# A change to a kernel

A Trainium2 kernel in raw Bass. Each change is traced through the code before it is run; then its result is given, and at the end why.

## The inputs

From the reference program:

~~~python
D_MODEL = 1024
BATCH = 1
SEQ = 256
DEPTH = 1
EPS = 1e-6
GDN_HEADS = 4
GDN_DK = 128
GDN_DV = 128
CONV_K = 4
CHUNK = 64
SWA_HEADS = 8
SWA_DH = 64
DILATED_BRANCHES = ((128, 1), (512, 4), (2048, 16))
SWA_BLOCK = 128
REL_BUCKETS = 32
REL_MAX_DIST = 2048
N_EXPERTS = 32
TOP_K = 4
D_FF = D_MODEL
SWIGLU_LIMIT = 7.0
SWIGLU_ALPHA = 1.702
MOE_BLOCK = 256
IN_WIDTHS = (GDN_HEADS * GDN_DK, GDN_HEADS * GDN_DK, GDN_HEADS * GDN_DV, GDN_HEADS * GDN_DV,
             GDN_HEADS, GDN_HEADS, SWA_HEADS * SWA_DH, SWA_HEADS * SWA_DH, SWA_HEADS * SWA_DH)
IN_DIM = sum(IN_WIDTHS)
CONV_DIM = 2 * GDN_HEADS * GDN_DK + GDN_HEADS * GDN_DV
MIX_WIDTH = GDN_HEADS * GDN_DV + SWA_HEADS * SWA_DH
kernel_name = 'hymba_gdn_dilated_swa_moe'
_drawn_inputs = setup_inputs
def setup_inputs(seed: int = 0) -> dict:
    key = jax.random.key(seed)
    ks = jax.random.split(key, 18)
    f32 = jnp.float32
    L = DEPTH
    nrm = jax.random.normal
    dt = jnp.exp(jax.random.uniform(ks[5], (L, GDN_HEADS), f32, math.log(1e-3), math.log(1e-1)))
    return {
        'x': nrm(ks[0], (BATCH, SEQ, D_MODEL), f32),
        'norm1_w': 1.0 + 0.05 * nrm(ks[1], (L, D_MODEL), f32),
        'w_in': nrm(ks[2], (L, D_MODEL, IN_DIM), f32) * D_MODEL ** -0.5,
        'conv_w': nrm(ks[3], (L, CONV_K, CONV_DIM), f32) * CONV_K ** -0.5,
        'a_log': jnp.log(jax.random.uniform(ks[4], (L, GDN_HEADS), f32, 1.0, 16.0)),
        'dt_bias': dt + jnp.log(-jnp.expm1(-dt)),
        'gdn_norm_w': 1.0 + 0.05 * nrm(ks[6], (L, GDN_DV), f32),
        'q_norm_w': 1.0 + 0.05 * nrm(ks[7], (L, SWA_DH), f32),
        'k_norm_w': 1.0 + 0.05 * nrm(ks[8], (L, SWA_DH), f32),
        'rel_bias': 0.5 * nrm(ks[9], (REL_BUCKETS, SWA_HEADS), f32),
        'w_out': nrm(ks[10], (L, MIX_WIDTH, D_MODEL), f32) * MIX_WIDTH ** -0.5,
        'norm2_w': 1.0 + 0.05 * nrm(ks[11], (L, D_MODEL), f32),
        'w_router': nrm(ks[12], (L, D_MODEL, N_EXPERTS), f32) * D_MODEL ** -0.5,
        'b_router': 0.01 * nrm(ks[13], (L, N_EXPERTS), f32),
        'w_gate_up': nrm(ks[14], (L, N_EXPERTS, D_MODEL, 2 * D_FF), f32) * D_MODEL ** -0.5,
        'b_gate_up': 0.01 * nrm(ks[15], (L, N_EXPERTS, 2 * D_FF), f32),
        'w_down': nrm(ks[16], (L, N_EXPERTS, D_FF, D_MODEL), f32) * D_FF ** -0.5,
        'b_down': 0.01 * nrm(ks[17], (L, N_EXPERTS, D_MODEL), f32),
    }
def setup_inputs(seed=0):
    import zlib
    import numpy as np
    out = dict(_drawn_inputs(seed))
    spreads = {}
    factors = {'k_norm_w': 4.171, 'b_gate_up': 8.0, 'b_down': 8.0}
    for name, (base, spread) in spreads.items():
        noise = np.random.default_rng([zlib.crc32(name.encode()), seed]).standard_normal(out[name].shape)
        drawn = base * np.exp(spread * noise) if base else spread * noise
        out[name] = __import__('jax').numpy.asarray(drawn.astype(out[name].dtype))
    for name, factor in factors.items():
        out[name] = (out[name] * factor).astype(out[name].dtype)
    return out
~~~

## The kernel

This version passes the check below. Parts that the changes do not touch are left out, as marked.

~~~python
import math
from contextlib import ExitStack
import concourse.bass as bass
import numpy as np
from concourse import mybir
ALU = mybir.AluOpType
ACT = mybir.ActivationFunctionType
AX_X = mybir.AxisListType.X
F32 = mybir.dt.float32
I32 = mybir.dt.int32
U32 = mybir.dt.uint32
P = 128
EPS = 1e-6
HG, DK = 4, 128
# ... lines 15 to 70 left out
def z_bank(user):
    return LATE_UNITS[user] if user in LATE_UNITS else 5 + RING.index(user) % 3
class Tally:
    def __init__(self, eng, sem):
        self.eng, self.sem, self.n = eng, sem, 0
    def mark(self, ins):
        ins.then_inc(self.sem, 1)
        self.n += 1
    def step(self, ins):
        self.mark(ins)
        self.eng.wait_ge(self.sem, self.n)
def hybrid_layer(nc, x, norm1_w, w_in, conv_w, a_log, dt_bias, gdn_norm_w, q_norm_w, k_norm_w,
                 rel_bias, w_out, norm2_w, w_router, b_router, w_gate_up, b_gate_up, w_down,
                 b_down, dist_table, out):
    S, D = x.shape[1], x.shape[2]
    T = S // P
    KT = D // P
# ... lines 88 to 90 left out
    MAXB = N_EXP + (S * TOP_K - N_EXP) // SLOTS + 1
    assert T == 2 and D == 1024 and w_in.shape[2] == C_SWA + 3 * HS * DH
    NB_MAX = MAXB - 1
    TW = S + P
    with ExitStack() as ctx:
        def sb(name, shape, dt=F32):
            return ctx.enter_context(nc.sbuf_tensor(name, shape, dt))
        def sem(name):
            return ctx.enter_context(nc.semaphore(name))
        SLOT = 2048
        ZPAD, ZSWA, MATS = 12 * (S + 4), 3 * T * 512, 6 * 512
        store = sb("store", [P, 4 * SLOT + ZPAD + ZSWA + MATS + 12 * SLOT])
        REST = 4 * SLOT + ZPAD + ZSWA + MATS
        END = REST + 8 * SLOT
        SIDE = END + 2 * SLOT
        assert ZPAD + ZSWA + MATS >= 4 * SLOT + 1024
        flow = sb("flow", [P, T * D + 2 * SLOT + T * D + 12 * S])
        hx = flow[:, 0:T * D].rearrange("p (t d) -> p t d", t=T)
        extra = flow[:, T * D:T * D + 2 * SLOT]
        arena = flow[:, T * D + 2 * SLOT:2 * T * D + 2 * SLOT]
        arena1 = arena.rearrange("p (t d) -> p t d", t=T)
        arena2 = store[:, END:END + KT * S].rearrange("p (k s) -> p k s", k=KT)
        zswa = store[:, 4 * SLOT + ZPAD:4 * SLOT + ZPAD + ZSWA].rearrange("p (u n) -> p u n", n=512)
        qkT = sb("qkT", [P, 2, HS // 2, S])
        zpad = store[:, 4 * SLOT:4 * SLOT + ZPAD].rearrange("p (c s) -> p c s", c=12)
        conv = flow[:, 2 * T * D + 2 * SLOT:].rearrange("p (c s) -> p c s", c=12)
        bias = store[:, SIDE:SIDE + SLOT].rearrange("p (h s) -> p h s", h=HS)
        gate = store[:, SIDE + SLOT:SIDE + SLOT + D].rearrange("p (t n) -> p t n", t=T)
        sc = store[:, SIDE + SLOT + D:SIDE + 2 * SLOT].rearrange("p (g n) -> p g n", g=2)
        pt = extra[:, 0:D].rearrange("p (g n) -> p g n", g=2)
        mats = store[:, REST - MATS:REST].rearrange("p (m n) -> p m n", n=512)
        ident = sb("ident", [P, P])
        ones = sb("ones", [P, P])
# ... lines 124 to 131 left out
        wba = gate[:, 0, S:S + KT * N_EXP].rearrange("p (k n) -> p k n", k=KT)
# ... lines 133 to 136 left out
        nrows = rows_sel[0:2 * KT, :]
        w12 = sb("w12", [P, 2 * KT])
        w2p = sb("w2p", [P, KT])
        nrm = sb("nrm", [P, 8, 32])
        rel = sb("rel", [REL_BUCKETS + 1, HS])
        parity = sb("parity", [1, MAXB], I32)
# ... lines 143 to 151 stand in the diff
        ug = arena1[:, 0, :].rearrange("p (t n) -> p t n", t=T)
        a1m = arena.rearrange("p (m n) -> p m n", n=512)
        zpm = store[:, 4 * SLOT:4 * SLOT + 6 * 512].rearrange("p (m n) -> p m n", n=512)
        MAT = [dict(N=mats[:, 3 * t + 0], L=mats[:, 3 * t + 1], A=mats[:, 3 * t + 2],
                    D=zpm[:, 3 * t + 0], E=zpm[:, 3 * t + 1], F=zpm[:, 3 * t + 2],
# ... lines 157 to 161 left out
        wout = store[:, REST + 4 * SLOT:REST + 8 * SLOT].rearrange("p (k n) -> p k n", n=D)
        bgu = store[:, REST - 512:REST]
        cv = flow[:, 2 * T * D + 2 * SLOT:].rearrange("p (m n) -> p m n", n=512)
# ... lines 165 to 167 left out
        actT_last, SGT_last, yb_last = pad, xgT[:, 0:S], sg
        yb = qk[:, 0]
        wr = yb[:, 0:KT * N_EXP].rearrange("p (k e) -> p k e", e=N_EXP)
        bdn = store[:, REST - 1024:REST - 512]
        SGT = qk[:, 1, 0:S]
        SEL = [qk[:, 1, S:S + P], rows_sel[:]]
        chosen = SEL
        oh_cur = qk[:, 1, S + T * SLOTS:S + T * SLOTS + SLOTS]
# ... lines 176 to 179 left out
        tables = store[0:N_EXP, REST - 1024:REST - 512]
# ... lines 181 to 192 left out
        rmT = r3[0:N_EXP, S:2 * S].rearrange("e (t n) -> e t n", t=T)
# ... lines 194 to 199 left out
        bank = [ctx.enter_context(nc.psum_tensor(f"bank{i}", [P, 512], F32)) for i in range(8)]
        swa_s = [bank[5], bank[6]]
        fd_dram = nc.dram_tensor("bias_by_distance", [HS, P, TW], F32, kind="Internal").ap()
        ld_x = [sem(f"ld_x{t}") for t in range(T)]
        ld_nrows, ld_w2p, ld_ba, ld_small, ld_rel = (
            sem(n) for n in ("ld_nrows", "ld_w2p", "ld_ba", "ld_small", "ld_rel"))
        ld_win = [sem(f"ld_win{i}") for i in range(4)]
        ld_first = sem("ld_first")
        ld_wout, ld_wr, ld_moe = sem("ld_wout"), sem("ld_wr"), sem("ld_moe")
        ld_tile = [sem(f"ld_tile{i}") for i in range(6)]
        ld_extra, ld_side = sem("ld_extra"), sem("ld_side")
        ld_end = [sem(f"ld_end{i}") for i in range(len(END_PIECES))]
        st_dist, ld_bias, st_out = sem("st_dist"), sem("ld_bias"), sem("st_out")
# ... lines 213 to 219 stand in the diff
        dec_dve, dec_act, g_ready, ug_ready = sem("dec_dve"), sem("dec_act"), sem("g_ready"), sem("ug_ready")
        gc_psum, gcrow_psum, gap_ready, e_ready = (
            sem(n) for n in ("gc_psum", "gcrow_psum", "gap_ready", "e_ready"))
        swa_sq, swa_ss, swa_root, swa_normed = sem("swa_sq"), sem("swa_ss"), sem("swa_root"), sem("swa_normed")
        qkT_psum = sem("qkT_psum")
# ... lines 225 to 253 left out
        CONV_AT = {1: 4, 2: 6, 3: 0, 4: 2, 5: 8, 6: 10}
# ... lines 255 to 257 left out
        def slot_at(slot, odd=0):
            if slot < 4:
                return slot * SLOT + odd * 4 * SLOT
            if slot < 8:
                return REST + (slot - 4) * SLOT + odd * 8 * SLOT
            return REST + (slot - 4) * SLOT
        def piece(j):
            at = slot_at(2 * (j % 4))
            return store[:, at:at + 2 * SLOT].rearrange("p (k n) -> p k n", n=512)
        def heads(ap, h=HG):
            return ap.rearrange("p (h n) -> p h n", h=h)
        def wide(cols, n):
            return cols.unsqueeze(2).to_broadcast([cols.shape[0], cols.shape[1], n])
        def each_head(mask):
            return mask.unsqueeze(1).to_broadcast([P, HG, P])
# ... lines 273 to 282 left out
        def tile_dst(tile, odd=0):
            return store[:, bass.ds(slot_at(2 * tile, odd), 2 * SLOT)]
# ... lines 285 to 287 left out
        def half_dst(half, odd):
            return store[:, bass.ds(slot_at(4 * half, odd), 4 * SLOT)]
        side = tile_dst(3, 1)
        @block.sync
        def _(sp):
            sp.dma_start(hx[:, 0, :], x[0, 0:P, :]).then_inc(ld_x[0], 16)
            sp.dma_start(hx[:, 1, :], x[0, P:2 * P, :]).then_inc(ld_x[1], 16)
            c0 = PIECES[0]
            sp.dma_start(piece(0)[:, 0:4], win[:, 0:4, c0:c0 + 512]).then_inc(ld_first, 16)
            sp.dma_start(piece(0)[:, 4:], win[:, 4:, c0:c0 + 512]).then_inc(ld_win[0], 16)
            sp.wait_ge(consts, 1)
# ... lines 299 to 301 left out
            for j, c0 in enumerate(PIECES):
                if j == 0:
                    continue
                if j >= 4:
                    sp.wait_ge(z_psum, 2 * (j - 4) + 3)
                sp.dma_start(piece(j), win[:, :, c0:c0 + 512]).then_inc(ld_win[j % 4], 16)
                if j == 3:
                    sp.wait_ge(dist_ready, 1)
                    sp.dma_start(fd_dram, fdist.unsqueeze(1).to_broadcast([HS, P, TW])).then_inc(st_dist, 16)
                if j == 4:
                    sp.wait_ge(st_dist, 16)
                    sp.dma_start(bias[:], bass.AP(fd_dram.tensor, S - 1 - P, [[TW - 1, P], [P * TW, HS], [1, S]])
                                 ).then_inc(ld_bias, 16)
                    sp.dma_start(wout, w_out[0].rearrange("(k p) n -> p k n", p=P)).then_inc(ld_wout, 16)
            for i in (3, 0, 1, 2):
                sp.wait_ge(z_psum, 2 * (3 if i == 3 else 4 + i) + 3)
                sp.dma_start(tile_dst(i), expert_tile(slice(0, 1), i)).then_inc(ld_tile[i], 16)
            sp.wait_ge(ld_tile[2], 16)
            sp.dma_start(tile_dst(2, 1), expert_tile(slice(1, 2), 2)).then_inc(ld_tile[2], 16)
            sp.dma_start(extra[:, D:], expert_tile(slice(1, 2), 4)[:, D:]).then_inc(ld_extra, 16)
# ... lines 322 to 326 left out
            sp.dma_start(side[:, 0:SLOT], expert_tile(slice(1, 2), 3)[:, 0:SLOT]).then_inc(ld_side, 16)
            sp.wait_ge(o_psum, 6)
            sp.wait_ge(gdn_dve, DVE_DONE[1, 12])
            sp.dma_start(tile_dst(1, 1), expert_tile(slice(1, 2), 1)).then_inc(ld_tile[1], 16)
# ... lines 331 to 333 left out
            for c in range(2):
                rows = slice(2 * N_EXP + N_EXP * c, 3 * N_EXP + N_EXP * c)
# ... lines 336 to 338 left out
            sp.dma_start(side[:, SLOT:], expert_tile(slice(1, 2), 3)[:, SLOT:]).then_inc(ld_tile[3], 16)
            sp.wait_ge(gdn_psum, PE_DONE[1, 13])
            sp.dma_start(tile_dst(0, 1), expert_tile(slice(1, 2), 0)).then_inc(ld_tile[0], 16)
            sp.dma_start(extra[:, 0:D], expert_tile(slice(1, 2), 4)[:, 0:D]).then_inc(ld_extra, 16)
            sp.wait_ge(w_used, 1)
            sp.dma_start(tile_dst(5), expert_tile(slice(0, 1), 5)).then_inc(ld_tile[5], 16)
            sp.wait_ge(h_psum, 2 * T)
            sp.dma_start(tile_dst(4), expert_tile(slice(0, 1), 4)).then_inc(ld_tile[4], 16)
# ... lines 347 to 352 left out
            def load_rows(m):
                for i in range(4):
                    sp.wait_ge(wgu_used, 4 * m + i - 3)
                    sp.wait_ge(ld_tile[i], 16 * m + 16)
                    sp.dma_start(tile_dst(i, (m + 1) % 2), expert_tile(slice(m + 1, m + 2), i)).then_inc(ld_tile[i], 16)
            def load_early():
                load_rows(1)
                sp.wait_ge(wdn_used, 1)
                sp.dma_start(tile_dst(4), expert_tile(slice(2, 3), 4)).then_inc(ld_tile[4], 16)
                sp.wait_ge(wdn_used, 2)
                sp.dma_start(tile_dst(5), expert_tile(slice(1, 2), 5)).then_inc(ld_tile[5], 16)
                load_rows(2)
                sp.wait_ge(wdn_used, 3)
                sp.dma_start(extra[:], expert_tile(slice(2, 3), 5)).then_inc(ld_extra, 16)
                sp.wait_ge(wdn_used, 4)
                sp.dma_start(tile_dst(5), expert_tile(slice(3, 4), 5)).then_inc(ld_tile[5], 16)
                load_rows(3)
                sp.wait_ge(wdn_used, 5)
                sp.dma_start(tile_dst(4), expert_tile(slice(3, 4), 4)).then_inc(ld_tile[4], 16)
# ... lines 372 to 388 left out
            sp.wait_ge(consts, 20)
# ... lines 390 to 410 left out
            dst, src = [tile_dst(i, odd) for i in range(2)], [expert_tile(bass.ds(e_last, 1), 4 + i) for i in range(2)]
            sp.wait_ge(wgu_used, 4 * three_less + 6)
            for i, f in enumerate(END_PIECES):
                half, last = f // 4, (END_PIECES + (KT,))[i + 1] - f
                c = slice(f % 4 * D, (f % 4 + last) * D)
                sp.dma_start(dst[half][:, c], src[half][:, c]).then_inc(ld_end[i], 16)
            for t in range(T):
                sp.wait_ge(out_left, t + 1)
                sp.dma_start(out[0, t * P:(t + 1) * P, 0:512], hx[:, t, 0:512]).then_inc(st_out, 16)
# ... lines 420 to 422 left out
        def _(pool):
            c = Tally(pool, consts)
            c.mark(pool.memset(wba[:], 0.0))
            c.mark(pool.memset(ones[:], 1.0))
            c.mark(pool.memset(ident[:], 0.0))
# ... lines 428 to 432 left out
            c.mark(pool.affine_select(ident[:], ident[:], [[-1, P]], ALU.not_equal, 1.0, base=0,
                                      channel_multiplier=1))
            c.mark(pool.memset(zpad[:, :, 0:CONV_K - 1], 0.0))
            c.mark(pool.affine_select(ucum[:], ones[:], [[1, P]], ALU.is_ge, 0.0, base=0,
                                      channel_multiplier=-1))
            c.mark(pool.affine_select(ustr[:], ones[:], [[1, P]], ALU.is_gt, 0.0, base=0,
# ... lines 439 to 451 left out
                                      [[16, P // 16], [0, 16]], ALU.is_ge, FAR, base=15,
                                      channel_multiplier=-1))
            c.mark(pool.affine_select(m_out[:].rearrange("p (b n) -> p b n", n=16),
                                      m_out[:].rearrange("p (b n) -> p b n", n=16),
                                      [[-16, P // 16], [0, 16]], ALU.is_gt, FAR, base=-15,
# ... lines 457 to 462 stand in the diff
                if u < 2:
                    pool.wait_ge(l2_psum, u + 1)
                else:
                    pool.wait_ge(swa_ss, u - 1)
                sq.mark(pool.tensor_tensor(sc[:, u % 2], zswa[:, u], zswa[:, u], ALU.mult))
# ... lines 468 to 470 left out
        def _(act):
            act.dma_start(nrows[0:KT, :], norm1_w.rearrange("a (k p) -> (a k) p", p=P)).then_inc(ld_nrows, 16)
            act.dma_start(nrows[KT:2 * KT, :], norm2_w.rearrange("a (k p) -> (a k) p", p=P)).then_inc(ld_nrows, 16)
            act.dma_start(rel[0:REL_BUCKETS, :], rel_bias).then_inc(ld_rel, 16)
            act.wait_ge(consts, 1)
            st = Tally(act, act_step)
            act.wait_ge(consts, 8)
            st.mark(act.activation(nrm[:, 0, 8:9], col[:, 2:3], ACT.Sqrt))
            xs = Tally(act, x_sq)
            for t in range(T):
                act.wait_ge(ld_x[t], 16)
                st.step(act.activation(junk[:, t, :], hx[:, t, :], ACT.Square, accum_out=nrm[:, 0, t:t + 1]))
                xs.mark(act.activation(nrm[:, 1, t:t + 1], nrm[:, 0, t:t + 1], ACT.Sqrt, bias=col[:, 0:1],
                                       scale=1.0 / D))
            small = [(gd[:, 0, 0], a_log.to_broadcast([P, HG])),
                     (gd[:, 1, 0], dt_bias.to_broadcast([P, HG])),
# ... lines 487 to 491 left out
                     (brt[:], b_router.to_broadcast([P, N_EXP]))]
            act.wait_ge(ld_first, 16)
            for dst, src in small:
                act.dma_start(dst, src).then_inc(ld_small, 16)
            z = Tally(act, z_evac)
            def evac(u):
                act.wait_ge(z_psum, {1: 1, 0: 2}.get(u, u + 1))
                src = bank[z_bank(u)]
                if u == 0:
                    z.mark(act.copy(baT, src[:, 0:S]))
                elif u <= 6:
                    act.wait_ge(consts, 10)
                    z.mark(act.copy(zpad[:, CONV_AT[u]:CONV_AT[u] + 2, 3:3 + S],
                                    src[:].rearrange("p (c s) -> p c s", c=2)))
                elif u <= 12:
                    z.mark(act.copy(zswa[:, u - 7], src[:]))
                else:
                    z.mark(act.copy(gate[:, u - 13], src[:]))
            def flip(u):
# ... lines 511 to 513 left out
                z.mark(act.activation(qkT[:, a, :, t * P:(t + 1) * P],
                                      heads(bank[z_bank(f"f{u}")][:]), ACT.Copy,
                                      scale=col[:, 17 + a:18 + a]))
            si = Tally(act, silu_ready)
            def silu(u):
                act.wait_ge(conv_ready, u)
                v = conv[:, CONV_AT[u]:CONV_AT[u] + 2, :]
                si.mark(act.activation(v, v, ACT.Silu))
            l2q = Tally(act, l2_sq)
            def square(u):
                act.wait_ge(silu_ready, si.n)
                v = conv[:, CONV_AT[u]:CONV_AT[u] + 2, :].rearrange("p c s -> p (c s)")
                l2q.mark(act.activation(L2_SQ[u - 1], v, ACT.Square))
            da = Tally(act, dec_act)
            er = Tally(act, e_ready)
            def decays(t):
                act.wait_ge(gap_ready, 2 + t)
# ... lines 531 to 537 stand in the diff
            st.step(act.activation(gd[:, 10:12], gd[:, 3:5], ACT.Abs))
            st.step(act.activation(gd[:, 10:12], gd[:, 10:12], ACT.Exp, scale=-1.0))
            da.mark(act.activation(gd[:, 0, 0], gd[:, 0, 0], ACT.Exp))
            da.mark(act.activation(gd[:, 10:12], gd[:, 10:12], ACT.Ln, bias=1.0))
            silu(1)
            square(1)
            evac(2)
            silu(2)
            square(2)
            evac(3)
            silu(3)
            square(3)
            evac(4)
# ... lines 551 to 559 left out
            evac(5)
# ... lines 561 to 569 left out
            evac(6)
# ... lines 571 to 574 left out
            def square_half(t, hf):
                act.wait_ge(h_ready, 2 * t + hf + 1)
                c = slice(hf * 512, (hf + 1) * 512)
                st.step(act.activation(hn[:, t, c], hx[:, t, c], ACT.Square,
                                       accum_out=nrm[:, 0, 2 * t + hf:2 * t + hf + 1]))
            def h_left(t):
# ... lines 581 to 583 left out
                hl.mark(act.copy(hnT[:, 0:4], heads(bank[TURN_BANK[2 * t]][:])))
# ... lines 585 to 592 left out
            def h_normed(t):
                act.wait_ge(h_rstd, t + 1)
                hnr.mark(act.activation(hn[:, t, :].rearrange("q (h i p) -> q h i p", h=2, i=4),
                                        hx[:, t, :].rearrange("q (h p i) -> q h i p", h=2, i=4), ACT.Copy,
# ... lines 597 to 602 left out
            for kind, a, s in ORDER:
                if kind == "z":
                    evac(a)
                elif kind == "s":
                    act.wait_ge(z_evac, evacuated(14))
# ... lines 608 to 614 left out
                elif kind == "gdn":
# ... lines 616 to 623 left out
                    elif s in ACT_STAGES:
                        act.wait_ge(gdn_psum, PE_DONE[a, s])
                        dst = {3: "E", 4: "N", 5: "E", 7: "N", 8: "E", 9: "N"}[s]
                        gdn.mark(act.copy(m[dst], X[:]))
                elif kind == "S":
# ... lines 629 to 654 left out
            def evacuate(b):
                act.wait_ge(SGT_psum, b + 1)
                act.copy(SGT, bank[7][:, 0:S]).then_inc(SGT_ready, 1)
            def window(b):
                at8 = act.value_load(win_at[0:1, bass.ds(b, 1)], min_val=0, max_val=KT * S * TOP_K)
                act.wait_ge(wgu_used, 4 * b)
                act.copy(xgT.rearrange("p (i h s) -> p i h s", i=4, h=2),
                         flow[:, bass.ds(at8, KT * SLOTS)].rearrange("p (s h i) -> p i h s", h=2, i=4)
                         ).then_inc(xgT_ready, 1)
            def output(b, src, dst=yb):
                act.wait_ge(wdn_used, 2 * b + 2)
                act.copy(dst, src[:]).then_inc(y_ready, 1)
# ... lines 667 to 695 left out
            Tally(act, rmT_ready).mark(act.copy(rmT, bank[6][0:N_EXP, S:2 * S].rearrange("e (t n) -> e t n", t=T)))
# ... lines 697 to 706 left out
            act.copy(SGT_last, bank[6][:, 0:S]).then_inc(SGT_ready, 1)
            output(two_less, bank[7])
            output(two_less + 1, bank[5], yb_last)
            for t in range(T):
                act.wait_ge(acc_done, 2 * t + 2)
                act.copy(hx[:, t, 512:D], bank[2 * t + 1][:]).then_inc(out_right, 1)
                act.wait_ge(out_right, t + 1)
                act.dma_start(out[0, t * P:(t + 1) * P, 512:D], hx[:, t, 512:D]).then_inc(st_right, 16)
        @block.vector
        def _(dve):
            st = Tally(dve, dve_step)
# ... lines 718 to 739 stand in the diff
            dd = Tally(dve, dec_dve)
            Tally(dve, ba_fold).mark(dve.reduce_sum(
                fold, ident[:].rearrange("p (c f) -> p f c", c=4)[:, 0:2 * HG, :], AX_X))
            dve.wait_ge(dist_psum, 1)
            Tally(dve, dist_ready).mark(dve.tensor_copy(fdist, bank[4][0:HS, 0:TW]))
# ... lines 745 to 750 left out
            dd.mark(dve.tensor_tensor(gd[:, 3], ba[:, :, HG:2 * HG],
                                      gd[:, 1, 0].unsqueeze(1).to_broadcast([P, T, HG]), ALU.add))
            dd.mark(dve.tensor_scalar(col[:, 17:18], col[:, 17:18], DH ** -0.5, None, ALU.mult))
            cr, l2 = Tally(dve, conv_ready), Tally(dve, l2_done)
            def convolve(u):
                dve.wait_ge(z_evac, evacuated(u))
                pair = (CONV_AT[u], CONV_AT[u] + 1)
                for c in pair:
                    st.mark(dve.tensor_scalar(conv[:, c, :], zpad[:, c, 0:S], cw[:, 0, c:c + 1], None, ALU.mult))
                for i in range(1, CONV_K):
                    for c in pair:
                        dve.wait_ge(dve_step, st.n - 1)
                        ins = dve.scalar_tensor_tensor(out=conv[:, c, :], in0=zpad[:, c, i:i + S],
# ... lines 764 to 778 left out
            dve.wait_ge(xT_psum, 2 * T)
# ... lines 780 to 791 left out
            for t in range(T):
                dve.wait_ge(gcrow_psum, t + 1)
                for h in range(HG):
                    c, row = slice(h * P, (h + 1) * P), bank[t][:, h * P:(h + 1) * P]
# ... lines 796 to 799 left out
                    last = dve.scalar_tensor_tensor(out=MAT[t]["A"][:, c], in0=row, scalar=gd[:, 5, t, h:h + 1],
# ... lines 801 to 805 left out
            for u in range(4):
                dve.wait_ge(l2_root, u + 1)
                c0 = CONV_AT[u + 1]
# ... lines 809 to 816 left out
            def h_add(t):
                for hf in range(2):
                    dve.wait_ge(h_psum, 2 * t + hf + 1)
                    v = hx[:, t, hf * 512:(hf + 1) * 512]
                    hr.mark(dve.tensor_tensor(v, bank[H_BANK[2 * t + hf]][:], v, ALU.add))
            def h_right(t):
                dve.wait_ge(hT_psum, 2 * t + 2)
                hrt.mark(dve.tensor_copy(hnT[:, 4:8], heads(bank[TURN_BANK[2 * t + 1]][:])))
# ... lines 825 to 837 left out
            def place(t):
# ... lines 839 to 841 left out
                sr.mark(dve.tensor_tensor(SEL[t].rearrange("p (b s) -> p b s", b=2),
                                          iota_p[:, 0:SLOTS].unsqueeze(1).to_broadcast([P, 2, SLOTS]),
# ... lines 844 to 851 left out
            for kind, a, s in ORDER:
                if kind == "z":
                    if 8 <= a <= 10:
                        u = a - 8
                        dve.wait_ge(swa_sq, u + 1)
                        ss.mark(dve.reduce_sum(nrm[:, 2, 8 * u:8 * u + 8], heads(sc[:, u % 2], HS), AX_X))
                    continue
                if kind == "n":
                    dve.wait_ge(swa_sq, 4)
                    ss.mark(dve.reduce_sum(nrm[:, 2, 24:32], heads(sc[:, 1], HS), AX_X))
                    dve.wait_ge(swa_root, 1)
                    st.step(dve.reciprocal(nrm[:, 3], nrm[:, 3]))
                    for u in range(2 * T):
                        sn.mark(dve.tensor_tensor(heads(zswa[:, u], HS), heads(zswa[:, u], HS),
# ... lines 866 to 876 left out
                if kind == "w":
                    dve.wait_ge(ld_wr, 16)
                    Tally(dve, wr_ready).mark(dve.tensor_tensor(wr, wr, wide(w12[:, KT:2 * KT], N_EXP), ALU.mult))
# ... lines 880 to 901 left out
                        st.step(dve.tensor_copy(m["D"], X[:]))
# ... lines 903 to 907 left out
                        st.step(dve.tensor_copy(m["D"], Y[:]))
# ... lines 909 to 914 left out
                        gdn.mark(dve.tensor_copy(m["D"], Y[:]))
# ... lines 916 to 932 left out
                            gdn.mark(dve.tensor_copy(m["D"], X[:]))
                        else:
                            st.step(dve.tensor_tensor(heads(m["F"]), heads(Y[:]), wide(gd[:, 7, t], P), ALU.mult))
                            gdn.mark(dve.tensor_tensor(m["D"], X[:], m["F"], ALU.add))
# ... lines 937 to 943 left out
                        st.step(dve.tensor_tensor(heads(m["D"]), heads(m["D"]), wide(nrm[:, 6, 4 * t:4 * t + 4], P),
                                                  ALU.mult))
                        gdn.mark(dve.tensor_tensor(m["D"], m["D"], gate[:, t], ALU.mult))
# ... lines 947 to 984 left out
            dve.tensor_copy(oh_cur, oh4[:, 0:1].to_broadcast([P, SLOTS])).then_inc(oh_ready, 1)
# ... lines 986 to 1000 left out
            def counts():
# ... lines 1002 to 1005 left out
                st.step(dve.tensor_scalar(within, ones[0:N_EXP, :], cnt, float(SLOTS), ALU.mult, ALU.min))
                Tally(dve, counts_ready).mark(dve.scalar_tensor_tensor(out=beyond, in0=ones[0:N_EXP, :], scalar=cnt,
# ... lines 1008 to 1011 left out
            def positions():
                dve.wait_ge(off_psum, 1)
                Tally(dve, win_ready).mark(dve.tensor_scalar(win_at[0:1, 0:N_EXP], bank[6][0:1, 96:96 + N_EXP], float(KT),
# ... lines 1015 to 1047 left out
            def sorted_half(chunk, half):
                at = KT * P * chunk
                return flow[:, at:at + KT * P].rearrange("p (s k) -> p k s", k=KT)[:, 4 * half:4 * half + 4]
            def sorted_rows(chunk):
                for i, half in enumerate((1, 0) if isinstance(chunk, int) and chunk < 2 else (0, 1)):
                    dve.wait_ge(ch_psum, 16 if chunk == 7 else 2 * chunk + i + 1)
                    src, w2 = heads(bank[6 - half][:]), wide(w2p[:, 4 * half:4 * half + 4], P)
                    if chunk == 6:
                        hd.mark(dve.tensor_tensor(heads(hold[half]), src, w2, ALU.mult))
                    else:
                        xs.mark(dve.tensor_tensor(sorted_half(chunk, half), src, w2, ALU.mult))
            def expert_block(b, last=False, chunk=None, beside=None, turned=bank[4]):
# ... lines 1060 to 1063 left out
                for t in range(T):
                    ins = dve.tensor_scalar(SG[:, t, :].rearrange("p (a s) -> p a s", a=2),
                                            iota_p[:, 0:SLOTS].unsqueeze(1).to_broadcast([P, 2, SLOTS]),
# ... lines 1067 to 1083 left out
                if not last:
                    dve.tensor_copy(oh_cur, oh4[:, bass.ds(b + 1, 1)].to_broadcast([P, SLOTS])
# ... lines 1086 to 1097 left out
            for half in range(2):
                xs.mark(dve.tensor_copy(sorted_half(6, half), heads(hold[half])))
# ... lines 1100 to 1103 left out
            for t in range(T):
                g4.mark(dve.tensor_copy(gates4[t].rearrange("p (c e) -> p c e", c=4),
                                        gates[t].unsqueeze(1).to_broadcast([P, 4, N_EXP])))
            nb = Tally(dve, nb_ready)
            st.step(dve.tensor_scalar(more, cnt, float(SLOTS), None, ALU.is_gt))
            for j in range(2, S // SLOTS):
                ins = dve.scalar_tensor_tensor(out=more, in0=cnt, scalar=float(j * SLOTS), in1=more,
                                               op0=ALU.is_gt, op1=ALU.add)
                (st.step if j < S // SLOTS - 1 else nb.mark)(ins)
            def later_tables():
# ... lines 1114 to 1132 left out
                tr.mark(dve.tensor_scalar(win_at[0:1, N_EXP:MAXB], bank[6][0:1, 384 + N_EXP:384 + MAXB], float(KT), None,
                                          ALU.mult))
                dve.wait_ge(tab_psum, 1)
                more_b = slice(N_EXP, MAXB)
# ... lines 1137 to 1146 left out
            expert_block(two_less + 1, last=True)
            for t in range(T):
                dve.wait_ge(acc_done, 2 * t + 1)
                dve.tensor_copy(hx[:, t, 0:512], bank[2 * t][:]).then_inc(out_left, 1)
        @block.tensor
# ... lines 1152 to 1170 stand in the diff
                i = RING.index(user)
                if i >= 3:
                    pe.wait_ge(z_evac, i - 2)
                return bank[z_bank(user)]
            def take_shared(step):
                for users, first in ((BANK4, None), (BANK7, ("z", "f2", None))):
# ... lines 1177 to 1180 left out
                    if kind == "z":
                        pe.wait_ge(z_evac, evacuated(a))
# ... lines 1183 to 1186 left out
            def unit(u, ks=range(KT), cs=(0, 1)):
                if ks[0] or cs[0]:
                    dst = bank[z_bank(u)]
                elif u in LATE_UNITS:
                    take_shared(("z", u, None))
                    dst = bank[z_bank(u)]
                else:
# ... lines 1194 to 1209 stand in the diff
                        ins = mm(dst[:], xnT[:, k, half * P:(half + 1) * P], w[:, k, :],
                                 start=k == 0, stop=k == KT - 1)
                else:
# ... lines 1213 to 1227 stand in the diff
            pe.wait_ge(w12_ready, 1)
            mm(bank[4][0:HS, 0:TW], rel[:], dtab, start=True, stop=True)
            Tally(pe, dist_psum).mark(tp(bank[4][:, TW:TW + CONV_K * 12], cw_rows, ident[0:CONV_K * 12, 0:CONV_K * 12]))
            pe.wait_ge(ba_fold, 1)
            pe.wait_ge(z_evac, evacuated(0))
# ... lines 1233 to 1235 left out
            unit(2)
            pe.wait_ge(g_ready, T)
            pe.wait_ge(cw_ready, 1)
            for t in range(T):
                mm(bank[4][:, 4 * t:4 * t + 4], ucum[:], gd[:, 9, t], start=True, stop=True)
                ins = mm(bank[4][:, 8 + 4 * t:12 + 4 * t], ones[:], gd[:, 9, t], start=True, stop=True)
            Tally(pe, gc_psum).mark(ins)
            unit(3)
            gr = Tally(pe, gcrow_psum)
            for t in range(T):
                pe.wait_ge(ug_ready, HG * (t + 1))
                gr.mark(mm(bank[t][:], ones[:], ug[:, t, :], start=True, stop=True))
            l2 = Tally(pe, l2_psum)
            def l2_sum(u):
# ... lines 1250 to 1252 left out
                l2.mark(mm(bank[L2_BANK[u]][:], ones[:], L2_SQ[u], start=True, stop=True))
            unit(4)
            unit(5)
# ... lines 1256 to 1258 left out
            unit(6, cs=(0,))
            l2_sum(3)
            unit(6, cs=(1,))
# ... lines 1262 to 1275 left out
            def add_residual(t, hf):
                mm(bank[2 * t + hf][:], ident[:], hx[:, t, 512 * hf:512 * (hf + 1)], start=True, stop=False,
                   skip_group_check=True)
            def add_mixture(t):
                pe.wait_ge(gT_ready, t + 1)
                for hf in range(2):
                    rows = slice(2 * N_EXP + N_EXP * hf, 3 * N_EXP + N_EXP * hf)
                    mm(bank[2 * t + hf][:], gT[t][rows, :], bdn[rows, :], start=False, stop=False,
                       skip_group_check=True)
            ht, lp, rk = (Tally(pe, q) for q in (hT_psum, lg_psum, rank_psum))
            def turn(i):
                t, q = divmod(i, 2)
                pe.wait_ge(h_ready, i + 1)
                for k in range(4):
                    c = (4 * q + k) * P
                    ins = tp(bank[TURN_BANK[i]][:, k * P:(k + 1) * P], hx[:, t, c:c + P], ident[:])
                ht.mark(ins)
            def logits(t, half):
# ... lines 1294 to 1298 left out
                for k in range(4 * half, 4 * half + 4):
                    ins = mm(bank[4][:, 32 * t:32 * t + N_EXP], hnT[:, k], wr[:, k, :],
                             start=k == 0, stop=k == KT - 1)
                if half:
                    lp.mark(ins)
            def ranks(t):
                pe.wait_ge(mask_ready, t + 1)
                ins = mm(bank[7][:, 32 * t:32 * t + N_EXP], ustr[:], mask[t], start=t == 0, stop=True,
                         skip_group_check=True)
                if t == 0:
                    ins = mm(bank[7][:, 32:64], ones[:], mask[0], start=False, stop=False, skip_group_check=True)
                rk.mark(ins)
            def gather(t, ks=range(KT)):
                for k in ks:
                    c = (k % 4) * P
                    ins = mm(bank[FIRST_BANK[k // 4]][:, c:c + P], h_rows(t, k), SEL[t],
                             start=t == 0 and k % 4 == 0, stop=t == T - 1, skip_group_check=True)
                return ins
            for kind, a, s in ORDER:
                if kind in "yz":
                    halved = ("y", a, None) in ORDER
                    if kind == "y":
                        unit(a, range(KT // 2))
                    else:
                        unit(a, range(KT // 2 if halved else 0, KT))
# ... lines 1324 to 1338 left out
                if kind == "f":
                    pe.wait_ge(swa_normed, a + 1)
                    dst = ring_bank(f"f{a}")
                    for c in range(4):
                        ins = tp(dst[:, c * P:(c + 1) * P], zswa[:, a, c * P:(c + 1) * P], ident[:])
                    qt.mark(ins)
                    continue
                if kind == "W":
# ... lines 1347 to 1355 left out
                    ins = project(a, range(HG, KT))
# ... lines 1357 to 1365 left out
                if kind == "gdn":
# ... lines 1367 to 1377 left out
                    def product(dst, lhsT, rhs, start=True, stop=True):
# ... lines 1379 to 1437 left out
                if kind == "S":
                    pe.wait_ge(z_evac, len(RING))
# ... lines 1440 to 1491 left out
            def offsets():
# ... lines 1493 to 1496 left out
                mm(bank[6][:, 96:96 + 2 * N_EXP], within, ustr[0:N_EXP, 0:2 * N_EXP], start=True, stop=False,
                   skip_group_check=True)
                Tally(pe, off_psum).mark(mm(bank[6][:, 128:128 + N_EXP], beyond, before, start=False, stop=True,
                                            skip_group_check=True))
# ... lines 1501 to 1513 left out
            def combine(final=False, ts=range(T)):
                turned, y = (SGT_last, yb_last) if final else (SGT, yb)
                for t in ts:
                    for hf in range(2):
                        last = mm(bank[2 * t + hf][:], turned[SLOTS * hf:SLOTS * (hf + 1), t * P:(t + 1) * P],
                                  y[SLOTS * hf:SLOTS * (hf + 1), :], start=False, stop=False,
                                  skip_group_check=True)
# ... lines 1521 to 1607 left out
            def down(b, half, last_at=None):
                last = last_at is not None
                dst, turned = (bank[5], actT_last) if last else (bank[7], actT)
# ... lines 1611 to 1752 left out
~~~

## The check

Each version is built for the chip and then run in the instruction-level simulator with its race detector on. The run must end, and the outputs must be finite and agree with the reference within bounds. A version can fail by a data race, a semaphore race, a deadlock, NaN or inf, wrong values, a read of memory that it has not written, or a refusal by the build. The simulator fills memory that was never written with NaN and refuses most reads of bytes that still belong to an earlier tile.

## Change 1, to the kernel above

~~~diff
--- before.py
+++ after.py
@@ -143,9 +143,11 @@
         nbl = sb("nbl", [1, 64], I32)
         win_at = sb("win_at", [1, MAXB], I32)
         hn = arena1
-        xnT = arena2
+        xT = arena2
         hnT = conv[:, 0:HG].rearrange("p c s -> p (c s)").rearrange("p (k n) -> p k n", n=P)
         diag = [sc[:, t, 0:P] for t in range(T)]
+        rstd_row = extra[:, D:D + S]
+        xnT = store[:, END + SLOT:END + 2 * SLOT].rearrange("p (k s) -> p k s", k=KT)
         junk = bias[:].rearrange("p h s -> p (h s)").rearrange("p (t d) -> p t d", t=T)
         baT, fold = gate[:, 0, 0:S], nrm[:, 7, 16:16 + 2 * HG]
         mix_gdn, mix_swa = conv[:, HG:2 * HG], conv[:, 2 * HG:3 * HG]
@@ -213,7 +215,8 @@
         consts, rel_one = sem("consts"), sem("rel_one")
         dve_step, act_step, pool_step = sem("dve_step"), sem("act_step"), sem("pool_step")
         w12_psum, w12_ready, wr_ready = sem("w12_psum"), sem("w12_ready"), sem("wr_ready")
-        x_sq, diag_ready, xT_psum, xnT_ready = sem("x_sq"), sem("diag_ready"), sem("xT_psum"), sem("xnT_ready")
+        x_sq, diag_ready, xT_psum, xT_ready = sem("x_sq"), sem("diag_ready"), sem("xT_psum"), sem("xT_ready")
+        row_psum, row_ready, xnT_ready = sem("row_psum"), sem("row_ready"), sem("xnT_ready")
         dist_psum, dist_ready, cw_ready = (sem(n) for n in ("dist_psum", "dist_ready", "cw_ready"))
         z_psum, z_evac, ba_psum = sem("z_psum"), sem("z_evac"), sem("ba_psum")
         ba_fold = sem("ba_fold")
@@ -457,6 +460,12 @@
                                       channel_multiplier=1))
             c.mark(pool.affine_select(m_tri[:], m_tri[:], [[1, P]], ALU.is_ge, -FAR, base=0,
                                       channel_multiplier=-1))
+            pool.wait_ge(row_ready, 1)
+            pool.wait_ge(xT_ready, 2 * T)
+            for q in range(2):
+                k = slice(q * KT // 2, (q + 1) * KT // 2)
+                pool.tensor_tensor(xnT[:, k, :], xT[:, k, :],
+                                   rstd_row.unsqueeze(1).to_broadcast([P, KT // 2, S]), ALU.mult).then_inc(xnT_ready, 1)
             sq = Tally(pool, swa_sq)
             for u in range(2 * T):
                 pool.wait_ge(z_evac, evacuated(u + 7))
@@ -531,7 +540,7 @@
                 er.mark(act.activation(MAT[t]["N"], MAT[t]["N"], ACT.Exp, scale=-1.0))
                 er.mark(act.activation(MAT[t]["L"], MAT[t]["L"], ACT.Exp, scale=-1.0))
                 er.mark(act.activation(MAT[t]["A"], MAT[t]["A"], ACT.Exp))
-            evac(1)
+            act.wait_ge(z_evac, 1)
             evac(0)
             act.wait_ge(dec_dve, 1)
             act.wait_ge(ld_small, 16 * 8)
@@ -718,22 +727,32 @@
             Tally(dve, rel_one).mark(dve.memset(rel[REL_BUCKETS:REL_BUCKETS + 1, :], 1.0))
             dve.wait_ge(consts, 9)
             dg = Tally(dve, diag_ready)
+            first_evac = Tally(dve, z_evac)
             def rstd_diag(t):
                 dve.wait_ge(x_sq, t + 1)
                 st.step(dve.reciprocal(nrm[:, 1, 2 + t:3 + t], nrm[:, 1, t:t + 1]))
                 dg.mark(dve.tensor_scalar(diag[t], ident[:], nrm[:, 1, 2 + t:3 + t], None, ALU.mult))
-            xt = Tally(dve, xnT_ready)
+            xt = Tally(dve, xT_ready)
             def turned_x(i):
                 t, q = divmod(i, 2)
                 dve.wait_ge(xT_psum, i + 1)
-                xt.mark(dve.tensor_tensor(xnT[:, 4 * q:4 * q + 4, t * P:(t + 1) * P], heads(bank[i][:]),
+                xt.mark(dve.tensor_tensor(xT[:, 4 * q:4 * q + 4, t * P:(t + 1) * P], heads(bank[i][:]),
                                           wide(w12[:, 4 * q:4 * q + 4], P), ALU.mult))
-            rstd_diag(0)
-            rstd_diag(1)
             dve.wait_ge(w12_psum, 1)
             Tally(dve, w12_ready).step(dve.tensor_copy(w12[:], bank[4][:, 0:2 * KT]))
-            for i in range(2 * T):
-                turned_x(i)
+            turned_x(0)
+            turned_x(1)
+            rstd_diag(0)
+            turned_x(2)
+            turned_x(3)
+            rstd_diag(1)
+            dve.wait_ge(row_psum, 1)
+            Tally(dve, row_ready).step(dve.tensor_copy(rstd_row, bank[7][:, 0:S]))
+            dve.wait_ge(z_psum, 1)
+            dve.wait_ge(consts, 10)
+            first_evac.mark(dve.tensor_tensor(
+                zpad[:, CONV_AT[1]:CONV_AT[1] + 2, 3:3 + S], bank[z_bank(1)][:].rearrange("p (c s) -> p c s", c=2),
+                rstd_row.unsqueeze(1).to_broadcast([P, 2, S]), ALU.mult))
             dve.wait_ge(consts, 20)
             st.mark(dve.tensor_copy(rep4[:].rearrange("e (c f) -> e c f", c=4),
                                     ident[0:N_EXP, 0:N_EXP].unsqueeze(1).to_broadcast([N_EXP, 4, N_EXP])))
@@ -1152,19 +1171,18 @@
         def _(pe):
             mm, tp = pe.matmul, pe.transpose
             pe.wait_ge(consts, 2)
-            for _ in range(6):
+            for _ in range(4):
                 mm(bank[7][:, 0:S], ones[:], ones[:].unsqueeze(1).to_broadcast([P, 2, P]), start=True, stop=True)
             xt = Tally(pe, xT_psum)
+            pe.wait_ge(consts, 9)
+            pe.wait_ge(ld_nrows, 32)
+            Tally(pe, w12_psum).mark(tp(bank[4][:, 0:2 * KT], nrows[:], ident[0:2 * KT, 0:2 * KT]))
             for i in range(2 * T):
                 t, q = divmod(i, 2)
-                pe.wait_ge(diag_ready, t + 1)
+                pe.wait_ge(ld_x[t], 16)
                 for k in range(4):
-                    ins = mm(bank[i][:, k * P:(k + 1) * P], hx[:, t, (4 * q + k) * P:(4 * q + k + 1) * P],
-                             diag[t], start=True, stop=True)
+                    ins = tp(bank[i][:, k * P:(k + 1) * P], hx[:, t, (4 * q + k) * P:(4 * q + k + 1) * P], ident[:])
                 xt.mark(ins)
-                if i == 0:
-                    pe.wait_ge(ld_nrows, 32)
-                    Tally(pe, w12_psum).mark(tp(bank[4][:, 0:2 * KT], nrows[:], ident[0:2 * KT, 0:2 * KT]))
             pe.wait_ge(consts, 20)
             z = Tally(pe, z_psum)
             def ring_bank(user):
@@ -1194,16 +1212,14 @@
                     dst = ring_bank(u)
                 if u == 0:
                     pe.wait_ge(ld_ba, 16)
+                    pe.wait_ge(xnT_ready, 2)
                     for k in range(KT):
                         c = N_EXP * (k % 4)
                         ins = mm(dst[c:c + N_EXP, 0:S], wba[:, k, :], xnT[:, k, :], start=k < 4, stop=k >= 4)
                     z.mark(ins)
                     return
                 j, half = divmod(u - 1, 2)
-                if u == 1:
-                    pe.wait_ge(ld_first, 16)
-                else:
-                    pe.wait_ge(ld_win[j % 4], 16 * (j // 4 + 1))
+                pe.wait_ge(ld_win[j % 4], 16 * (j // 4 + 1))
                 w = piece(j)
                 if j >= 3:
                     for k in ks:
@@ -1213,15 +1229,28 @@
                     for c in cs:
                         c0 = (2 * half + c) * P
                         for k in range(KT):
-                            if u == 1 and (c, k) == (0, 4):
-                                pe.wait_ge(xnT_ready, 2 * T)
-                                pe.wait_ge(ld_win[0], 16)
                             ins = mm(dst[:, c * S:(c + 1) * S], w[:, k, c0:c0 + P], xnT[:, k, :],
                                      start=k == 0, stop=k == KT - 1)
                 if ks[-1] == KT - 1 and cs[-1] == 1:
                     z.mark(ins)
-            pe.wait_ge(xnT_ready, 2 * T - 1)
-            unit(1)
+            def first_unit():
+                dst, w = bank[z_bank(1)], piece(0)
+                pe.wait_ge(ld_first, 16)
+                pe.wait_ge(xT_ready, 2 * T - 1)
+                for q in range(2):
+                    if q:
+                        pe.wait_ge(xT_ready, 2 * T)
+                        pe.wait_ge(diag_ready, T)
+                        for t in range(T):
+                            ins = mm(bank[7][:, t * P:(t + 1) * P], ones[:], diag[t], start=True, stop=True)
+                        Tally(pe, row_psum).mark(ins)
+                        pe.wait_ge(ld_win[0], 16)
+                    for c in range(2):
+                        for k in range(4 * q, 4 * q + 4):
+                            ins = mm(dst[:, c * S:(c + 1) * S], w[:, k, c * P:(c + 1) * P], xT[:, k, :],
+                                     start=(c, k) == (0, 0), stop=k == KT - 1, skip_group_check=True)
+                z.mark(ins)
+            first_unit()
             unit(0)
             pe.wait_ge(ld_rel, 48)
             pe.wait_ge(rel_one, 1)
~~~

### Trace

1. The hunks in order.
 - Names: arena2 becomes `xT`. New are `rstd_row = extra[:, D:D + S]` and `xnT = store[:, END + SLOT:END + 2 * SLOT]`.
 - Semaphores: `xT_ready`, `row_psum`, `row_ready` are added, and `xnT_ready` changes producer.
 - Pool: two `tensor_tensor` multiplies, xT by rstd_row into xnT.
 - ACT: `evac(1)` becomes `act.wait_ge(z_evac, 1)`.
 - DVE: x is turned with w12 first, diagonals are interleaved, then come the row copy from bank 7 and the evacuation of unit 1.
 - PE: four warm-up matmuls, plain transposes, w12 transpose first, unit 0 waiting for `xnT_ready` 2, and `first_unit` replacing `unit(1)`.

2. Space and overlap of xnT. KT*S = 8*256 = 2048 = SLOT, so xnT fills END+2048 to END+4096, ending exactly at SIDE; xT fills END to END+2048. `store` ends at REST+12*SLOT = END+4*SLOT, so there is no growth. Which printed name shares these bytes? `tile_dst(2, 1)` starts at slot_at(4,1) = REST+8*SLOT = END and covers both buffers. SP issues it after the loop over (3, 0, 1, 2), whose last wait is z_psum 2*6+3 = 15. Units 0 to 14 make 15 increments, so every projection has finished reading xnT, and Pool's reads of xT precede unit 0. wout ends at END and bias starts at SIDE. Views in the left-out lines, L2_SQ among them, cannot be placed.

3. rstd_row covers extra columns 1024 to 1279. `extra[:, D:]` is loaded after that same z_psum 15. Its readers are Pool before xnT_ready 2 and DVE before z_evac 1, both before unit 0 is evacuated. `pt` ends at D. Even L2_SQ in extra would be written after `silu(1)`, behind evac(0), and so after both readers.

4. Identity for the transposes. Is ident complete when PE reads it? The memset before `evac(1)`'s old wait of consts 10 is the zpad one, and the ident `affine_select` stands just before it, so it is mark 9. `pe.wait_ge(consts, 9)` covers it, and `ld_nrows` 32 is two DMAs of 16. hx is covered by `pe.wait_ge(ld_x[t], 16)`. Transposes go from fp32 SBUF to fp32 PSUM.

5. Turning. i=0 is (t0,q0) in bank 0, i=1 is (t0,q1), i=2 is (t1,q0), i=3 is (t1,q1) in bank 3. Each DVE read waits for `xT_psum` i+1, and PE has moved to another bank. w12 lands in bank 4; DVE copies it with `.step` before `turned_x(0)`. The later bank 4 matmul waits for `w12_ready`. The gcrow matmuls reuse banks 0 and 1 after PE has waited for xT_ready 4.

6. first_unit readiness. With q=0 it reads k 0 to 3 over all 256 tokens, that is i=0 and i=2; `xT_ready` >= 2*T-1 = 3 gives i=0,1,2. With q=1 it needs i=1 and 3 and waits for 4. Weights: k 0 to 3 are behind `ld_first`, k 4 to 7 behind `ld_win[0]` 16. Unit 2 (j=0, half 1) waits for ld_win[0] 16, and PE has already waited for ld_first.

7. first_unit accumulation. Are two column groups in one bank safe with a single start? By the Trainium skill's PSUM page, `first_mm` clears the bits of the whole 2 KiB bank, and a later matmul without it overwrites where the bit is clear.
 - (c=0,k=0) starts; k=1 to 3 add.
 - (c=1,k=0) finds clear bits in columns 256 to 511 and overwrites; k=1 to 3 add.
 - In q=1 no start occurs, so k=4 to 7 add on both halves.
 This is the first idiom of that page, with disjoint columns. The weight columns c*P match the old (2*half+c)*P for half 0.

8. Row matmuls. `ones` times diag[t] puts rstd of token s in column t*128+s on every partition. The second start clears bits in bank 7, not data, so columns 0 to 127 survive. PE waits for `diag_ready` T = 2 first. They sit inside the open bank-of-unit-1 group, but in bank 7; z_bank gives 5 + index % 3.
 Can unit 1 itself be in bank 7? evac order and `{1: 1, 0: 2}` put unit 1 first in RING, hence bank 5, with unit 0 in 6 and unit 2 in 7. Unit 2 takes bank 7 without a ring wait. Does it race with DVE's copy of bank 7? PE passed `xnT_ready` 2 in unit 0; Pool issued those after `row_ready` 1, which DVE's copy raises on completion. Ordered.

9. DVE evacuation. `.step` on row_ready makes rstd_row visible to DVE. It then waits for z_psum 1 and consts 10, the zpad border memset. Operands are [P,2,256] from PSUM, [P,2,256] broadcast from SBUF and output in SBUF: one PSUM tensor input, fp32, legal. Scaling by token after the projection equals projecting scaled x, since the token is the free column. convolve(1) waits for z_evac.

10. z_evac now has two incrementers. Can ACT's increments meet the wait for 1? ACT executes `act.wait_ge(z_evac, 1)` before any z.mark, so value 1 is always DVE's and 2 is ACT's evac(0). The ring wait of i=3 for 1 therefore means bank 5 is free. ACT's z.n now lags by one, but no printed line reads it.

11. Pool. Slices are k 0:4 and 4:8; both operands and the output are SBUF. Core-to-core staleness does not arise, since xT and rstd_row come from DVE by semaphore and the two products are independent. The consts marks precede the new waits, so `consts` 20 is reachable.

12. Deadlock walk. PE transposes need only loads and consts 9. DVE turns 0 and 1, then diag 0 needs x_sq 1, from ACT, which needs ld_x and consts 8. Then come turns 2 and 3 and diag 1. PE reaches xT_ready 3, 4 and diag_ready 2, then marks row_psum. DVE copies; Pool scales; PE finishes z_psum 1; DVE raises z_evac 1; PE unit 0 gets xnT_ready 2; ACT gets z_psum 2. No cycle.

13. Reuse of old scratch. junk lies in bias, which SP loads at j=4 after z_psum 3; ACT's squares are ordered through x_sq, diag_ready and PE. diag lies in sc, which Pool overwrites only after l2_psum 1, later than the row matmuls. Both orderings survive the change.

14. Weighing. No fault follows from the printed lines. The riskiest access is unit 2's write to bank 7 after DVE's row copy, closed by `pe.wait_ge(xnT_ready, 2)` through `pool.wait_ge(row_ready, 1)`. The residual doubt is a left-out view in END+SLOT or extra. The forecast is that this version passes.

Verdict before the run: it passes the check (chance of passing: 86 in 100).

### Result

The version passed the check.

## Why change 1 passed

A near version deadlocked:

~~~text
DeadlockException: Deadlock detected!
simulate(): machine quiescent with 38 timeline(s) still parked — deadlock:
  The program has branches, so an instruction said to be still to come may never run.
  Core 0: PE is stuck at I-2761 (Matmult, kernel.py:1250): xT_ready (Sem142) is 0 and must be >= 3. Nothing found on this core adds to it.
  Core 0: PL is stuck at I-1126 (EventSemaphore, just before kernel.py:467): row_ready (Sem144) is 0 
~~~

From that version to this one:

~~~diff
--- before.py
+++ after.py
@@ -733,5 +733,5 @@
                 st.step(dve.reciprocal(nrm[:, 1, 2 + t:3 + t], nrm[:, 1, t:t + 1]))
                 dg.mark(dve.tensor_scalar(diag[t], ident[:], nrm[:, 1, 2 + t:3 + t], None, ALU.mult))
-            xt = Tally(dve, xnT_ready)
+            xt = Tally(dve, xT_ready)
             def turned_x(i):
                 t, q = divmod(i, 2)
~~~

The easiest thing to break is the split of one semaphore into two. DVE's turned x now goes to `xT`, and `xnT_ready` belongs to Pool's scaled product. Every consumer of the unscaled tile waits on `xT_ready`: PE for `2 * T - 1` = 3 and then 4, Pool for `2 * T` = 4. The line that feeds them is `xt = Tally(dve, xT_ready)`, through four `xt.mark` calls.

The near version differs only there, with `xt = Tally(dve, xnT_ready)`. Its message says PE is stuck on `xT_ready`, which "is 0 and must be >= 3", with nothing found that adds to it. PE therefore never issues the row matmuls behind that wait. DVE has no `row_psum`, so `row_ready` stays 0, where Pool is parked.

The deciding rule comes from code and message: a wait needs increments on the same semaphore. In the passing version, the four marks release `first_unit`, `row_psum` follows, DVE raises `row_ready`, Pool raises `xnT_ready` to 2, and unit 0 proceeds.

Inside `first_unit`, `start=(c, k) == (0, 0)` keeps both column halves right. The Trainium skill's PSUM page says a start clears the whole bank's bits, while a later write without it overwrites clear columns and adds to set ones.

The trace in hindsight. The forecast was right. Step 12 decided it by walking the chain from turned x through `row_psum`, `row_ready` and `xnT_ready`; step 6 recounts the thresholds 3 and 4 against the four turns. Step 12 never quotes the Tally line that the near version changes. Steps 4 and 8 infer the mark numbers and the banks of units 0 to 2, since part of the Pool setup and `RING` are left out. Steps 2, 10 and 14 left doubts about unseen views in `extra` and the END area, and unseen uses of `z.n`; the pass settles these for the simulator run only. A chip run of this version is not run.

To carry over. When a change splits one staged buffer into two with separate semaphores, check for each new wait that the producer's counter names that same semaphore and reaches the threshold before anything that depends on the waiter.
